# A change to a kernel

A Trainium2 kernel in raw Bass. Each change is traced through the code before it is run; then its result is given, and at the end why.

## The inputs

From the reference program:

~~~python
D_MODEL = 1024
BATCH = 1
SEQ = 512
DEPTH = 2
SSM_WIDTH = D_MODEL // 2
SSM_GROUP = 16
SSM_GROUPS = SSM_WIDTH // SSM_GROUP
SSM_STATE = 64
POOL_WIDTH = D_MODEL // 2
POOL_WINDOWS = (2, 4, 8, 16)
POOL_GROUP = POOL_WIDTH // len(POOL_WINDOWS)
HEAD_DIM = 64
N_HEADS = (D_MODEL // 2) // HEAD_DIM
N_KV_HEADS = 2
GQA_GROUP = N_HEADS // N_KV_HEADS
ATTN_WIDTH = N_HEADS * HEAD_DIM
KV_WIDTH = N_KV_HEADS * HEAD_DIM
BRANCH_WIDTH = D_MODEL // 2
N_BRANCH = 3
CMP_BLOCK = 32
CMP_STRIDE = 16
CMP_HIDDEN = 256
SEL_BLOCK = 64
SEL_TOP = 16
WINDOW = 512
Q_BLOCK = 64
ROPE_THETA = 10000.0
FF_HIDDEN = -(-8 * D_MODEL // (3 * 256)) * 256
DEEPNORM_ALPHA = (2 * DEPTH) ** 0.25
DEEPNORM_BETA = (8 * DEPTH) ** -0.25
LN_EPS = 1e-5
NEG = -1e30
IN_SIZES = (SSM_WIDTH, POOL_WIDTH, ATTN_WIDTH) + (KV_WIDTH,) * 6 + (3 * N_HEADS, N_BRANCH * D_MODEL)
IN_WIDTH = sum(IN_SIZES)
IN_OFFSETS = tuple(sum(IN_SIZES[:i + 1]) for i in range(len(IN_SIZES) - 1))
~~~

The reference program's inputs, by name, type and shape:

~~~text
x: float32 [1, 512, 1024]
positions: int32 [1, 512]
w_in: float32 [2, 1024, 5400]
ssm_a_re: float32 [2, 32, 64]
ssm_a_im: float32 [2, 32, 64]
ssm_log_dt: float32 [2, 32]
ssm_b_re: float32 [2, 32, 64, 16]
ssm_b_im: float32 [2, 32, 64, 16]
ssm_c_re: float32 [2, 32, 16, 64]
ssm_c_im: float32 [2, 32, 16, 64]
ssm_d: float32 [2, 512]
ssm_w_glu: float32 [2, 512, 1024]
pool_w: float32 [2, 4, 128, 128]
pool_scale: float32 [2, 512]
cmp_pos: float32 [2, 2, 32, 64]
cmp_w1: float32 [2, 2, 2048, 256]
cmp_b1: float32 [2, 2, 256]
cmp_w2: float32 [2, 2, 256, 64]
w_branch: float32 [2, 3, 512, 1024]
w_out: float32 [2, 1024, 1024]
ln_g: float32 [2, 2, 1024]
ln_b: float32 [2, 2, 1024]
ffn_w_in: float32 [2, 1024, 5632]
ffn_w_out: float32 [2, 2816, 1024]
~~~

## The kernel

This version passes the check below. Parts that the changes do not touch are left out, as marked.

~~~python
import math
from contextlib import ExitStack
import numpy as np
import concourse.bass as bass
from concourse import mybir
D, S, L, P = 1024, 512, 2, 128
KD = D // P
FF = 2816
KF = FF // P
HD, CH, NCMP, CSTR = 64, 256, 31, 16
NP = 32
SG, SC, SN = 32, 16, 64
TAP, NCH = 8, S // 8
GP = SG // 2
# ... lines 15 to 18 left out
GELU_A, GELU_B = 0.044715, math.sqrt(2.0 / math.pi)
# ... lines 20 to 30 left out
OQ0 = OB1 + 6
# ... lines 32 to 36 left out
NSLAB = OG + NG
# ... lines 38 to 54 left out
def build_program(nc, wstream, w1s, smalls, norms, consts, xin, pos, out):
# ... lines 56 to 60 left out
    ADD, SUB, MUL, MAX, MIN = ALU.add, ALU.subtract, ALU.mult, ALU.max, ALU.min
    scr_u = nc.dram_tensor("scratch_u", (4, SC, 8, TAP, NCH), f32).ap()
    scr_y = nc.dram_tensor("scratch_y", (4, SC, TAP, 8, NCH), f32).ap()
    scr_k = nc.dram_tensor("scratch_k", (4, SC, 8, 2 * P), f32).ap()
    base = -(-nc.sbuf_base // 32) * 32
    used = {}
    def place(name, at, shape, dt=f32):
        n = 1
        for d in shape[1:]:
            n *= d
        used[name] = (at, at + n)
        return nc.alloc_sbuf_tensor_at(name, shape, dt, offset=base + 4 * at)
# ... lines 73 to 88 left out
    big_at = top[0]
# ... lines 90 to 95 left out
    w1 = place("w1", big_at, [P, 2, 16 * CH])
    nsh = place("nsh", big_at + 8192, [P, 4, S], f32r)
    nsl = place("nsl", big_at + 10240, [P, 4, S], f32r)
    plh = place("plh", big_at + 12288, [P, 4, S], f32r)
    pll = place("pll", big_at + 14336, [P, 4, S], f32r)
    glh = place("glh", big_at + 16384, [P, 4, S], f32r)
    gll = place("gll", big_at + 18432, [P, 4, S], f32r)
    upool = place("upool", big_at + 20480, [P, 4, S])
    ys_at = top[0]
    ysh = own("ysh", [P, 4, S], f32r)
    ysl = own("ysl", [P, 4, S], f32r)
    mgh = place("mgh", ys_at, [P, KD, S], f32r)
# ... lines 108 to 119 left out
    gq = own("gq", [P, 4, 24])
# ... lines 121 to 125 left out
    pa = place("pa", big_at + 8192, [P, 10, S])
    at = big_at + 8192 + 10 * S
    def more(name, shape):
        nonlocal at
        t = place(name, at, shape)
        at += -(-int(np.prod(shape[1:])) // 8) * 8
        return t
    eph = more("eph", [P, 2, GP, NCH])
    r8m = more("r8m", [P, GP, NCH])
    lam = more("lam", [P, 2, 9, GP])
    php = more("php", [P, 2, 9, GP])
    coef = more("coef", [P, 2, GP])
    rp = more("rp", [P, 9, GP])
# ... lines 139 to 148 stand in the diff
    srot = more("srot", [P, 2, 4, NCH])
    gsc = more("gsc", [P, 2, 4, NCH])
    y8 = more("y8", [P, 8, NCH])
    assert at <= big_at + 6144
    yfm = place("yfm", big_at + 6144, [P, 4, S])
    at = xf_at
    vmat = more("vmat", [P, 2, 4, TAP * SC])
    vt = more("vt", [P, 2, 4, P])
    wmat = more("wmat", [P, 2, 4, 9 * SC])
    u8 = more("u8", [P, 8, NCH])
    assert at <= xf_at + 4096
    at = big_at + 8192
    toep_b = more("toep_b", [P, 8, P])
    wmat_b = more("wmat_b", [P, 2, 4, 9 * SC])
# ... lines 163 to 175 stand in the diff
    zb = more("zb", [P, 2, 16, 2, NCMP])
    assert at <= ys_at + 4096
    hid = place("hid", big_at + 20480 + 1024, [P, 4, 2 * NCMP])
    hgt = place("hgt", big_at + 20480 + 1280, [P, 4, 2 * NCMP])
    hidt = place("hidt", big_at + 20480 + 1536, [P, CH])
    rt1 = place("rt1", big_at + 20480 + 512, [P, S])
    rt2 = place("rt2", big_at + 20480 + 1024, [P, S])
    at = big_at + 12288
    prob = more("prob", [P, 3, 2, S])
    probt = more("probt", [P, 2, 2, S])
    pct = more("pct", [2 * NP, S])
    pc_b = more("pc_b", [P, 4, 2, NP])
    qraw_b = more("qraw_b", [P, S])
    qsh_b = more("qsh_b", [P, S])
    qraw_a = place("qraw_a", big_at + 11776, [P, S])
    qsh_a = place("qsh_a", big_at + 3584, [P, S])
    pc_a = place("pc_a", big_at + 10880, [P, 4, 2, NP])
    qraws = (qraw_a, qraw_b)
    qt1 = place("qt1", used["toep"][0] + S, [P, S])
    assert at <= big_at + 20480
# ... lines 196 to 201 left out
    tg2 = place("tg2", big_at + 20480, [P, 2, S])
# ... lines 203 to 206 left out
    ft = place("ft", ys_at, [P, 2, S])
    fa = place("fa", ys_at + 1024, [P, 2, S])
    fb = place("fb", ys_at + 2048, [P, 2, S])
    ctx = ExitStack()
    with ctx:
        ps = ctx.enter_context(nc.psum_tensor("ps", [P, 8, S], f32))
        def sem(name):
            return ctx.enter_context(nc.semaphore(name))
        raw_loaded = [sem("raw_loaded_even"), sem("raw_loaded_odd")]
        hi_ready, lo_ready, slab_done = sem("hi_ready"), sem("lo_ready"), sem("slab_done")
        act_out_freed, dve_out_freed = sem("act_out_freed"), sem("dve_out_freed")
        x_in = [sem("x_in_%d" % g) for g in range(4)]
        x_hi, x_ready = sem("x_hi"), sem("x_ready")
        consts_in, small_in = sem("consts_in"), sem("small_in")
        w1_in = [sem("w1_keys_in"), sem("w1_values_in")]
        rope_arg, rope_done = sem("rope_arg"), sem("rope_done")
        toep_zero = sem("toep_zero")
        qgate_psum, qgate_copied, qgate_tok, qgate_tanh = (sem(n) for n in ("qgate_psum", "qgate_copied", "qgate_tok", "qgate_tanh"))
        krot_psum, krot_done = sem("krot_psum"), sem("krot_done")
        vtok_psum, vtok_ready = sem("vtok_psum"), sem("vtok_ready")
        z_perm, z_ready = sem("z_perm"), sem("z_ready")
        z2_in = [sem("z2_keys_in"), sem("z2_values_in")]
        hid_tok, hid_copied, hid_psum, hid_biased, hid_ready = (
            sem(n) for n in ("hid_tok", "hid_copied", "hid_psum", "hid_biased", "hid_ready"))
        kc_psum, kc_ready = sem("kc_psum"), sem("kc_ready")
        masks_ready = sem("masks_ready")
        gelu_arg, gelu_tanh = sem("gelu_arg"), sem("gelu_tanh")
# ... lines 234 to 242 stand in the diff
        qrot_psum, q_shifted, q_ready = sem("qrot_psum"), sem("q_shifted"), sem("q_ready")
        cs_psum, cs_taken, cs_shift, cs_exp, cs_ready, cs_tpsum, cs_tready = (
            sem(n) for n in ("cs_psum", "cs_taken", "cs_shift", "cs_exp", "cs_ready", "cs_tpsum", "cs_tready"))
        s_psum, s_max, s_exp, s_ratio, p_first, p_second, s_tpsum, pt_first, pt_second, o_psum, o_hi, o_ready = (
            sem(n) for n in ("s_psum", "s_max", "s_exp", "s_ratio", "p_first", "p_second", "s_tpsum", "pt_first", "pt_second", "o_psum", "o_hi", "o_ready"))
        pool_ready, mix_psum, mix_hi, mix_ready = sem("pool_ready"), sem("mix_psum"), sem("mix_hi"), sem("mix_ready")
        glu_tanh, glu_raw, glu_hi, glu_ready = sem("glu_tanh"), sem("glu_raw"), sem("glu_hi"), sem("glu_ready")
        mg_tanh, mg_raw, mg_hi, mg_ready = sem("mg_tanh"), sem("mg_raw"), sem("mg_hi"), sem("mg_ready")
        t_psum, ln_var, ln_sd, ln_scalars, ln_first, ln_second, xt_psum, ln_x = (
            sem(n) for n in ("t_psum", "ln_var", "ln_sd", "ln_scalars", "ln_first", "ln_second", "xt_psum", "ln_x"))
        ff_tanh, ff_raw, ff_hi, ff_ready = sem("ff_tanh"), sem("ff_raw"), sem("ff_hi"), sem("ff_ready")
        out_done = sem("out_done")
# ... lines 255 to 274 left out
        def smv(name, *shape):
            a, b = SM[name]
            v = sm[:, a:b]
            if len(shape) == 2:
                v = v.rearrange("p (a b) -> p a b", a=shape[0])
            return v
        def cnv(name):
            a, b = CN[name]
            return cn[:, a:b]
        def par_c(name, j):
            return smv(name, GP, SC)[:, 4 * j:4 * j + 4, :]
        def over(tab, q, n, j):
            return tab[:, q, 0:n, 4 * j:4 * j + 4].rearrange("p t g -> p g t").unsqueeze(3).to_broadcast([P, 4, n, SC])
        def taps(x, n):
            return x.unsqueeze(2).to_broadcast([P, 4, n, SC])
        v4 = "p (g t c) -> p g t c"
        def bc(ap, axis, n):
            v = ap.unsqueeze(axis)
            shape = list(v.shape)
            shape[axis] = n
            return v.to_broadcast(shape)
# ... lines 296 to 312 left out
        def _(pool):
# ... lines 314 to 323 left out
            for j in range(4):
                pool.dma_start(scr_k[j, :, :, 0:P], toep[0:SC, :, :]).then_inc(k_zeroed, 16)
            def tt(o, a, b, op):
                return pool.tensor_tensor(o, a, b, op)
            def cmul(orr, oi, ar, ai, br, bi, t1, t2):
                tt(t1, ar, br, MUL)
                tt(t2, ai, bi, MUL)
                pool.drain()
                tt(orr, t1, t2, SUB)
                pool.drain()
                tt(t1, ar, bi, MUL)
                tt(t2, ai, br, MUL)
                pool.drain()
                return tt(oi, t1, t2, ADD)
            for l in range(L):
# ... lines 339 to 354 left out
                tt(lam[:, 1, :, :], php[:, 1, :, :], rp[:, :, :], MUL).then_inc(lam_ready, 1)
# ... lines 356 to 407 left out
        def _(pe):
# ... lines 409 to 491 left out
            ident = cnv("ident")
            for l in range(L):
                hl_ = l * (NSLAB // 2)
# ... lines 495 to 497 left out
                for i in range(2, NA1):
                    x_slab(hl_ + i // 2, i % 2, i % 2, act_out_freed, ao + (i + 1))
                pe.wait_ge(small_in, l * 16 + 16)
                wg = smv("wg", KD, 32)
# ... lines 502 to 506 left out
                for i in (2, 0, 1):
                    pe.wait_ge(act_out_freed, ao + 2 + 3)
                    pe.matmul(ps[:, 4 + i, :], cnv("rot"), pa[:, i, :], start=True, stop=True).then_inc(krot_psum, 1)
                pe.wait_ge(act_out_freed, ao + 2 + 6)
                for v in range(2):
                    for t in range(4):
                        m = pe.transpose(ps[:, 2 + v, P * t:P * t + P], pa[:, 4 + v, P * t:P * t + P], ident)
                    m.then_inc(vtok_psum, 1)
                def a2_slab(i):
                    x_slab(hl_ + (OA2 + i - i % 2) // 2, i % 2, i % 2, act_out_freed, ao + OA2 + (i + 1))
                pe.wait_ge(qgate_copied, l + 1)
                a2_slab(0)
                for t in range(4):
                    m = pe.matmul(ps[:, 7, 24 * t:24 * t + 24], gqt[:, P * t:P * t + P], cnv("sum4"), start=True, stop=True)
                m.then_inc(qgate_tok, 1)
                a2_slab(1)
                a2_slab(2)
                pe.wait_ge(z_ready, l * 2 + 2)
                pe.wait_ge(krot_done, l * 3 + 3)
                for j in range(2):
                    pe.wait_ge(w1_in[j], (l + 1) * 16)
                for t in range(16):
                    for j in range(2):
# ... lines 530 to 548 stand in the diff
                    pe.wait_ge(vt_ready, b + 1)
                    pe.wait_ge(u8_in[j], (l + 1) * 16)
                    if j:
                        pe.wait_ge(x_state_taken, b)
                    for q in range(2):
                        for g in range(8):
                            par, gp = g % 2, g // 2
                            m = pe.matmul(ps[64 * par:64 * par + 64, 1, (4 * q + gp) * NCH:(4 * q + gp + 1) * NCH],
                                          vt[:, q, gp, 64 * par:64 * par + 64], u8s[j][:, g, :], start=True, stop=True)
                    m.then_inc(x_state_psum, 1)
                def s5_outputs(b, j):
# ... lines 560 to 564 left out
                    tp, wm, u = toeps[j % 2], wmats[j % 2], u8s[j]
                    def o(gp, par):
                        return ps[:, 6 + par, gp * NCH:(gp + 1) * NCH]
                    for gp in range(4):
                        for par in range(2):
                            pe.matmul(o(gp, par), tp[:, 2 * gp + par, :], u[:, 2 * gp + par, :], start=gp == 0, stop=False)
                    for gp in range(4):
                        for q in range(2):
                            for par in range(2):
                                rows = slice(64 * par, 64 * par + 64)
                                m = pe.matmul(o(gp, par), wm[rows, q, gp, SC:9 * SC], hst[rows, q, gp, 0:NCH], start=False,
                                              stop=gp == 3 and q == 1)
# ... lines 577 to 592 stand in the diff
                for h in range(2):
                    for m2 in range(2):
                        pe.matmul(ps[64 * h:64 * h + 64, 6, 0:NCMP], w2[:, m2, :], hgt[:, m2, NCMP * h:NCMP * h + NCMP],
                                  start=m2 == 0, stop=m2 == 1)
                for h in range(2):
                    for m2 in range(2):
                        m = pe.matmul(ps[NP * h:NP * h + NCMP, 7, 0:HD], hgt[:, 2 + m2, NCMP * h:NCMP * h + NCMP], w2[:, 2 + m2, :],
# ... lines 600 to 614 stand in the diff
                        m = pe.matmul(ps[:, bank, 2 * NP * t:2 * NP * t + 2 * NP], q[:, P * t:P * t + P], kct[:, :], start=True, stop=True)
                    m.then_inc(cs_psum, 1)
                def compressed_turned(j):
                    pc = att_bufs(j)[2]
                    for t in range(4):
                        m = pe.transpose(ps[0:2 * NP, 3, P * t:P * t + P], pc[:, t, :, :].rearrange("p v n -> p (v n)"), ident)
                    m.then_inc(cs_tpsum, 1)
                def scores(i):
# ... lines 623 to 625 left out
                    for kv in range(2):
                        rows = slice(64 * kv, 64 * kv + 64)
                        pe.matmul(ps[:, sbank(i) + kv, 0:n], q[rows, P * t:P * t + P], kro[rows, br, 0:n], start=True, stop=False)
# ... lines 629 to 631 left out
                def turned(i):
# ... lines 633 to 635 left out
                    for k in range(t + 1):
                        for kv in range(2):
                            bank, at = turned_at(i, kv)
                            m = pe.transpose(ps[:, bank, at + P * k:at + P * k + P], prob[:, i % 3, kv, P * k:P * k + P], ident)
                    m.then_inc(s_tpsum, 1)
                def weighted(i):
# ... lines 642 to 653 left out
                    if br and t:
                        for t2 in range(t) if t == 1 else ():
                            pe.matmul(ps[:, 7, P * t2:P * t2 + P], vct[:, :], pct[:, P * t2:P * t2 + P], start=False, stop=False)
# ... lines 657 to 666 left out
                pe.wait_ge(lo_ready, l * NSLAB + (OQ0 + 4))
                pe.wait_ge(vt_ready, l * 4 + 4)
                products(4, (OQ0 + 1) % 2, [(k, k) for k in range(KD)], xh, xl).then_inc(slab_done, 1)
                pe.wait_ge(ka_copied, l * 4 + 4)
                pe.wait_ge(act_out_freed, ao + 2 + (OQ0 + 1))
                pe.matmul(ps[:, 2, :], cnv("rot"), qraw_a[:, :], start=True, stop=True).then_inc(qrot_psum, 1)
# ... lines 673 to 676 left out
                pe.wait_ge(act_out_freed, ao + (OQ0 + 4))
# ... lines 678 to 749 left out
        def _(act):
            def split_hi(h, c):
                act.wait_ge(raw_loaded[c % 2], (h + (c // 2 + 1)) * 16)
                act.wait_ge(slab_done, h * 2 + (c + 1))
                act.activation(whi[:, c % 2, :], raw[:, c % 2, :], ACT.Copy).then_inc(hi_ready, 1)
# ... lines 755 to 808 left out
            for l in range(L):
                hl_ = l * (NSLAB // 2)
                ao = l * ACT_OUTS
                def a1_split(i):
                    split_hi(hl_ + i // 2, i % 2 + 1)
                def a1_out(i):
                    slab_out(hl_ + i // 2, i % 2)
                    act.activation(pa[:, i, :], ps[:, i % 2 if i > 1 else 4 + i, :], ACT.Copy).then_inc(act_out_freed, 1)
                act.wait_ge(small_in, l * 16 + 16)
                act.activation(st[:, 0, :], smv("ldt"), ACT.Exp).then_inc(dt_ready, 1)
# ... lines 819 to 831 left out
                def load_z2(n, j):
                    act.wait_ge(z_perm, l * 2 + (n + 1))
                    for e in range(2):
                        for h in range(2):
                            act.dma_start(z2[64 * e:64 * e + 64, j, h, :], zpm[64 * h:64 * h + 64, j, e, :]).then_inc(z2_in[j], 16)
                act.wait_ge(qgate_psum, l + 1)
                act.activation(gqt[:, :], ps[:, 7, :], ACT.Copy).then_inc(qgate_copied, 1)
                load_z2(0, 1)
                act.wait_ge(vtok_psum, l * 2 + 2)
                act.activation(vtok[:, :, :, :].rearrange("p v t d -> p (v t d)"), ps[:, 2:4, :].rearrange("p b n -> p (b n)"), ACT.Copy)\
                   .then_inc(vtok_ready, 1)
                def a2_split(i):
                    split_hi(hl_ + (OA2 + i - i % 2) // 2, i % 2 + 1)
                def a2_out(i):
                    slab_out(hl_ + (OA2 + i - i % 2) // 2, i % 2)
# ... lines 847 to 849 left out
                    x.then_inc(act_out_freed, 1)
                def store_u(i):
                    act.wait_ge(act_out_freed, ao + 2 + (OA2 + i + 1))
                    act.dma_start(scr_u[i].rearrange("c g t n -> g c (t n)"), pa[:, 6 + i, :]).then_inc(u_stored, 16)
# ... lines 854 to 870 stand in the diff
                    rows = scr_k[j].rearrange("c g x -> (c g) x")
# ... lines 872 to 897 stand in the diff
                        act.wait_ge(y_stored, b * 16)
                    for par in range(2):
                        x = act.activation(y8[:, :, :].rearrange("p (g q) n -> p q g n", q=2)[:, par, :, :],
                                           ps[:, 6 + par, 0:4 * NCH].rearrange("p (g n) -> p g n", g=4), ACT.Copy)
# ... lines 902 to 905 left out
                def b1_split(i):
                    split_hi(hl_ + OB1 // 2, i)
                def u_out(i, n, bank):
                    slab_out(hl_, n)
                    act.activation(upool[:, i, :], ps[:, bank, :], ACT.Copy).then_inc(act_out_freed, 1)
                def gate_out(g, n, bank):
                    slab_out(hl_, n)
                    act.activation(gates[:, g, :], ps[:, bank, :], ACT.Tanh, scale=0.5).then_inc(act_out_freed, 1)
                def query_out(j, n, bank):
                    slab_out(hl_, n)
                    act.activation(att_bufs(j)[0][:, :], ps[:, bank, :], ACT.Copy, scale=SCALE).then_inc(act_out_freed, 1)
                def b1_out(i):
                    if i % 2 == 0:
                        u_out(i // 2, OB1 + i, 0)
# ... lines 920 to 959 stand in the diff
                store_y(l * 4 + 3, 3)
                def compressed_exp(j):
                    act.wait_ge(cs_shift, l * 4 + (j + 1))
                    pc = att_bufs(j)[2]
# ... lines 964 to 984 left out
                gate_out(3, OQ0 + 2, 6)
                act.wait_ge(y_stored, l * 64 + 64)
                for i in range(32):
# ... lines 988 to 1000 left out
                    if u % 2 == 0 and not (j == 3 and u == 2):
                        split_hi(hl_, n + 1 + (1 if j == 3 and u == 0 else 0))
                    if i < 30:
                        exps(i + 2)
                    if u == 1:
                        if j < 3:
                            query_out(j + 1, n, 6)
                        act.wait_ge(gelu_arg, l * 5 + j + 2)
                        act.activation(ygt[:, :], ygt[:, :], ACT.Tanh, scale=GELU_B).then_inc(gelu_tanh, 1)
# ... lines 1010 to 1020 left out
                for g in range(4):
                    act.wait_ge(mix_psum, l * 4 + (g + 1))
                    act.activation(plh[:, g, :], ps[:, 4 + g, :], ACT.Copy, scale=smv("psc")[:, g:g + 1]).then_inc(mix_hi, 1)
# ... lines 1024 to 1065 left out
        def _(dve):
# ... lines 1067 to 1071 left out
            def tt(o, a, b, op):
                return dve.tensor_tensor(o, a, b, op)
            def cmul(orr, oi, ar, ai, br, bi, t1, t2, conj=False, neg_i=False):
                tt(t1, ar, br, MUL)
                tt(t2, ai, bi, MUL)
                dve.drain()
                tt(orr, t1, t2, ADD if conj else SUB)
                dve.drain()
                tt(t1, ar, bi, MUL)
                tt(t2, ai, br, MUL)
                dve.drain()
                if neg_i:
                    return dve.scalar_tensor_tensor(oi, t1, -1.0, t2, MUL, SUB)
                return tt(oi, t1, t2, SUB if conj else ADD)
            def cmul4(orr, oi, ar, ai, br, bi, t, conj=False, taken=None):
# ... lines 1087 to 1093 left out
                tt(orr, t[0], t[1], ADD if conj else SUB)
                return tt(oi, t[2], t[3], SUB if conj else ADD)
            def to_phase(x, co, k):
                dve.tensor_scalar(k, x, 1.0 / (2 * math.pi), MAGIC, MUL, ADD)
# ... lines 1098 to 1100 left out
                for part in (TWO_PI_1, TWO_PI_2, TWO_PI_3):
                    dve.scalar_tensor_tensor(x, k, -part, x, MUL, ADD)
                    dve.drain()
                dve.tensor_scalar(x, x, PI_F, -PI_F, MIN, MAX)
                dve.drain()
# ... lines 1106 to 1119 stand in the diff
                    dve.bn_stats(lnst[:, t, 0, :], ps[:, tile_bank(0, t), :])
            def second_stats(n, t, done):
                if t < 3:
                    dve.wait_ge(t_psum, n * 3 + t + 1)
                else:
# ... lines 1125 to 1128 left out
            def variances(half):
                pair = slice(2 * half, 2 * half + 2)
                dve.drain()
                dve.tensor_scalar(lnrs[:, pair], lnmv[:, pair, 1], EPS / ALPHA ** 2, None, ADD).then_inc(ln_var, 1)
            def scalars(n, half):
                pair = slice(2 * half, 2 * half + 2)
# ... lines 1135 to 1138 left out
            def halves(n, half, g, rt, last):
                if last:
                    if g % 2:
                        dve.wait_ge(xt_psum, n * 8 + 4 * half + g + 1)
                        for m in range(2):
                            at = n % 2 * 16 + 2 * g + m
                            src = ps[:, turned_bank(half, g), 2 * P * m:2 * P * m + 2 * P].rearrange("p (t j) -> p t j", j=P)
                            x = dve.tensor_scalar(token_view(rt, half, g)[:, m, :, :], src, nrm[:, n // 2, at:at + 1], nrm[:, n // 2, at + 8:at + 9], MUL, ADD)
# ... lines 1147 to 1190 left out
            def signed_phases():
                to_phase(sin_t[:, :], cos_t[:, :], kro[:, 1, :])
                dve.tensor_scalar(sin_t[:, :], sin_t[:, :], cnv("sgn"), None, MUL).then_inc(rope_arg, 1)
                dve.tensor_copy(identb[:, :], cnv("ident")).then_inc(masks_ready, 1)
                dve.tensor_copy(identr[:, :], cnv("ident"))
                dve.tensor_copy(dmaskb[:, :], cnv("dmask")).then_inc(masks_ready, 1)
# ... lines 1197 to 1210 left out
            for l in range(L):
                hl_ = l * (NSLAB // 2)
                ao = l * ACT_OUTS
                def a1_lo(i):
                    split_lo(hl_ + i // 2, i % 2 + 1)
                dve.wait_ge(dt_ready, l + 1)
                are, aim = smv("are"), smv("aim")
# ... lines 1218 to 1227 left out
                dve.tensor_scalar(st[:, 5, :], lam[:, 0, 1, :], 1.0, None, SUB)
# ... lines 1229 to 1231 left out
                tt(st[:, 6, :], st[:, 6, :], st[:, 7, :], ADD)
                dve.drain()
                dve.reciprocal(st[:, 6, :], st[:, 6, :])
                cmul(st[:, 8, :], st[:, 9, :], are, aim, st[:, 5, :], lam[:, 1, 1, :], st[:, 10, :], st[:, 11, :], conj=True)
                dve.drain()
                tt(coef[:, 0, :], st[:, 8, :], st[:, 6, :], MUL)
                tt(coef[:, 1, :], st[:, 9, :], st[:, 6, :], MUL)
# ... lines 1239 to 1242 left out
                for n, i in enumerate((2, 0, 1)):
# ... lines 1244 to 1247 left out
                    if i < 2:
                        tt(kro[:, i, :], rt1[:, :], rt2[:, :], ADD).then_inc(krot_done, 1)
                    else:
                        v = "p (m e) -> p m e"
                        tt(zpm[:, 0, :, :].rearrange("p e m -> p m e"), rt1[:, :].rearrange(v, e=2), rt2[:, :].rearrange(v, e=2), ADD)\
                            .then_inc(krot_done, 1)
                    dve.drain()
                    if i == 2:
# ... lines 1256 to 1275 stand in the diff
                        dve.wait_ge(y_psum, b - 1)
                    wmat = wmats[j % 2]
                    t1, t2 = ta[:, :].rearrange(v4, g=4, c=SC), tb[:, :].rearrange(v4, g=4, c=SC)
# ... lines 1279 to 1307 stand in the diff
                    g4 = slice(4 * j, 4 * j + 4)
                    dve.drain()
                    if j == 0:
                        dve.wait_ge(eph_ready, l + 1)
                    dve.wait_ge(x_state_psum, b + 1)
                    xs = [ps[:, 1, 4 * NCH * q:4 * NCH * (q + 1)] for q in range(2)]
                    er, ei = (eph[:, q, g4, :].rearrange("p g n -> p (g n)") for q in range(2))
                    sr, si = (srot[:, q, :, :].rearrange("p g n -> p (g n)") for q in range(2))
                    temps = [x[:, a:a + 256] for x in (ta, tb) for a in (0, 256)]
                    cmul4(sr, si, er, ei, xs[0], xs[1], temps, conj=True, taken=x_state_taken)
                    dve.drain()
                    for q in range(2):
                        dve.tensor_tensor_scan(gsc[:, q, :, :].rearrange("p g n -> p (g n)"), r8m[:, g4, :].rearrange("p g n -> p (g n)"),
                                               srot[:, q, :, :].rearrange("p g n -> p (g n)"), 0.0, MUL, ADD)
                    dve.drain()
                    if j:
                        dve.wait_ge(y_psum, b)
# ... lines 1325 to 1334 stand in the diff
                    dve.tensor_scalar(kct[rows, NP * h:NP * h + NCMP], ps[rows, 6, 0:NCMP], 0.5, None, MUL)
                for h in range(2):
# ... lines 1337 to 1360 stand in the diff
                        dve.wait_ge(qrot_psum, l + 1)
                    else:
                        dve.wait_ge(q_shifted, l * 192 + 64 * j)
                    tt(qt1[:, :], q[:, :], cos_t[:, :], MUL)
                    tt(q_shift[:, :], q_shift[:, :] if j else ps[:, 2, :], sin_t[:, :], MUL)
                    dve.drain()
                    tt(q[:, :], qt1[:, :], q_shift[:, :], ADD).then_inc(q_ready, 1)
# ... lines 1368 to 1370 left out
                def over_heads(name):
                    return cnv(name).rearrange("p (t n) -> p t n", n=NP).unsqueeze(2).to_broadcast([P, 4, 2, NP])
                def compressed_in(j, bank):
                    dve.wait_ge(cs_psum, l * 4 + (j + 1))
                    pc = att_bufs(j)[2]
                    tt(pc[:, :, :, :], ps[:, bank, 0:8 * NP].rearrange("p (t v n) -> p t v n", v=2, n=NP), over_heads("cadd"), ADD).then_inc(cs_taken, 1)
# ... lines 1377 to 1382 left out
                def compressed_scale(j):
                    pc = att_bufs(j)[2]
                    dve.wait_ge(cs_exp, l * 4 + (j + 1))
                    dve.tensor_reduce(sc, pc[:, :, :, :].rearrange("p t v n -> p (t v) n"), AX.X, ADD)
# ... lines 1387 to 1389 left out
                    tt(al.rearrange("p (t v) -> p t v", v=2), sc.rearrange("p (t v) -> p t v", v=2), gq[:, :, 6 * j:6 * j + 4:3], MUL)
# ... lines 1391 to 1399 left out
                def scale(i):
# ... lines 1401 to 1406 left out
                    tt(rat, rat, gq[:, t, 6 * j + 1 + br:6 * j + 5 + br:3], MUL).then_inc(s_ratio, 1)
# ... lines 1408 to 1412 left out
                def gelu_in(j):
# ... lines 1414 to 1419 left out
                    tt(ygt[:, :], ygt[:, :], y, MUL).then_inc(gelu_arg, 1)
                def gelu_out(j):
                    dve.wait_ge(gelu_tanh, l * 5 + (j + 2))
                    dve.scalar_tensor_tensor(ygt[:, :], ygt[:, :], 1.0, yfm[:, j, :], ADD, MUL).then_inc(ygelu_ready, 1)
# ... lines 1424 to 1466 left out
                with dve.Fori(0, NGL // 2) as i:
                    h = hl_ + OGL // 2 + i
                    for c in range(2):
                        split_lo(h, c + 1)
                        dve.wait_ge(glu_tanh, l * 4 + i * 2 + (c + 1))
                        dve.scalar_tensor_tensor(gv[:, :], gt[:, :], 1.0, ps[:, 2 * c, :], ADD, MUL).then_inc(glu_raw, 1)
# ... lines 1473 to 1482 left out
                for c in range(2 * NC):
# ... lines 1484 to 1489 left out
                    if q in (0, 1):
# ... lines 1491 to 1494 left out
                        dve.scalar_tensor_tensor(dst[:, :, :].rearrange(flat), gates[:, gate:gate + 2, :].rearrange(flat), 1.0,
                                                 ps[:, 2 * q:2 * q + 2, :].rearrange(flat), ADD, MUL).then_inc(dve_out_freed, 2)
                    if q == 4:
                        slab_out(h, c)
                        dve.wait_ge(mg_tanh, l * 4 + pr + 2)
                        dve.scalar_tensor_tensor(tmp[:, :, :].rearrange(flat), tg2[:, :, :].rearrange(flat), 1.0,
                                                 ps[:, 2:4, :].rearrange(flat), ADD, MUL).then_inc(dve_out_freed, 4)
# ... lines 1502 to 1539 left out
def packed(v):
# ... lines 1541 to 1546 left out
    for l in range(L):
# ... lines 1548 to 1583 left out
        def by_tokens(w):
            rows = w.reshape(-1, 2, P, 2, 4, P).transpose(3, 0, 2, 1, 4, 5)
# ... lines 1586 to 1608 left out
    dsk = np.zeros((L, P, SG), f)
# ... lines 1610 to 1664 left out
~~~

## The check

Each version is built for the chip and then run in the instruction-level simulator with its race detector on. The run must end, and the outputs must be finite and agree with the reference within bounds. A version can fail by a data race, a semaphore race, a deadlock, NaN or inf, wrong values, a read of memory that it has not written, or a refusal by the build. The simulator fills memory that was never written with NaN and refuses most reads of bytes that still belong to an earlier tile.

## Change 1, to the kernel above

~~~diff
--- before.py
+++ after.py
@@ -139,10 +139,10 @@
     st = more("st", [P, 16, GP])
     u8_c = more("u8_c", [P, 8, NCH])
     hst = more("hst", [P, 2, 4, NCH + 1])
-    bch = more("bch", [P, 2, 4, SC])
     ta = more("ta", [P, 576])
     tb = more("tb", [P, 576])
     gqt = place("gqt", at, [P, S])
+    bch = place("bch", at, [P, 2, GP, SC])
     at += S
     assert at <= big_at + 20480, at - big_at
     at = big_at + 4096
@@ -163,13 +163,12 @@
     u8_b = more("u8_b", [P, 8, NCH])
     assert at <= big_at + 8192 + 6 * S
     vmat_b = place("vmat_b", big_at + 2048, [P, 2, 4, TAP * SC])
-    bch_b = place("bch_b", big_at + 3072, [P, 2, 4, SC])
     u8_d = place("u8_d", big_at + 8192 + 6 * S, [P, 8, NCH])
-    vmats, bchs = (vmat, vmat_b), (bch, bch_b)
+    vmats = (vmat, vmat_b)
     toeps, wmats, u8s = (toep, toep_b), (wmat, wmat_b), (u8, u8_b, u8_c, u8_d)
     ygt = place("ygt", used["toep"][0], [P, S])
     kam = place("kam", ys_at, [SC, 8, P])
-    skip = place("skip", ys_at + 1024, [SC, 8, SC])
+    skip = place("skip", ys_at + 1024, [SC, SG, SC])
     at = ys_at
     zpm = more("zpm", [P, 2, 2, S // 2])
     z2 = more("z2", [P, 2, 2, S // 2])
@@ -234,9 +233,10 @@
         dt_ready, angle_ready, sincos_ready = (sem(n) for n in ("dt_ready", "angle_ready", "sincos_ready"))
         lam_ready, eph_ready = (sem(n) for n in ("lam_ready", "eph_ready"))
         u_stored, u8_in = sem("u_stored"), [sem("u8_in_%d" % j) for j in range(4)]
-        mats_even_ready, vt_psum, vt_ready, ka_psum, ka_copied, ka_ready, k_stored, k_zeroed = (
-            sem(n) for n in ("mats_even_ready", "vt_psum", "vt_ready", "ka_psum", "ka_copied", "ka_ready", "k_stored", "k_zeroed"))
+        mats_even_ready, vt_psum, vt_ready, ka_psum, ka_copied, skip_ready, k_stored, k_zeroed = (
+            sem(n) for n in ("mats_even_ready", "vt_psum", "vt_ready", "ka_psum", "ka_copied", "skip_ready", "k_stored", "k_zeroed"))
         mats_ready = [mats_even_ready, sem("mats_odd_ready")]
+        vmat_ready = sem("vmat_ready")
         toep_in = [sem("toep_in_even"), sem("toep_in_odd")]
         x_state_psum, x_state_taken, h_ready, y_psum, y8_ready, y_stored, yfm_in = (sem(n) for n in ("x_state_psum", "x_state_taken", "h_ready", "y_psum", "y8_ready", "y_stored", "yfm_in"))
         ygelu_ready, ys_hi, ys_ready = sem("ygelu_ready"), sem("ys_hi"), sem("ys_ready")
@@ -530,19 +530,26 @@
                         m = pe.matmul(ps[64 * j:64 * j + 2 * NCMP, 6, 0:CH], zb[:, j, t, :, :].rearrange("p h n -> p (h n)"),
                                       w1[:, j, t * CH:t * CH + CH], start=t == 0, stop=t == 15)
                 m.then_inc(hid_tok, 1)
-                def s5_mats(b, j):
+                def s5_turn(b, j):
                     if j:
-                        pe.wait_ge(ka_copied, b)
-                    pe.wait_ge(mats_ready[j % 2], l * 2 + (j // 2 + 1))
+                        pe.wait_ge(vt_ready, b)
+                    pe.wait_ge(vmat_ready, b + 1)
                     for q in range(2):
                         for g in range(4):
                             m = pe.transpose(ps[:, 4 + q, P * g:P * g + P], vmats[j % 2][:, q, g, :], ident)
                     m.then_inc(vt_psum, 1)
+                def s5_kernels(b, j):
+                    if j:
+                        pe.wait_ge(ka_copied, b)
+                    pe.wait_ge(mats_ready[j % 2], l * 2 + (j // 2 + 1))
                     for g in range(4):
                         for q in range(2):
                             for par in range(2):
                                 rows = slice(64 * par, 64 * par + 64)
-                                m = pe.matmul(ps[0:SC, 2 + par, P * g:P * g + P], bchs[j % 2][rows, q, g, :], wmats[j % 2][rows, q, g, 0:P],
+                                if q:
+                                    pe.matmul(ps[0:SC, 2 + par, P * g:P * g + SC], skip[:, 8 * j + 2 * g + par, :], ident[0:SC, 0:SC],
+                                              start=False, stop=False)
+                                m = pe.matmul(ps[0:SC, 2 + par, P * g:P * g + P], bch[rows, q, 4 * j + g, :], wmats[j % 2][rows, q, g, 0:P],
                                               start=q == 0, stop=q == 1)
                     m.then_inc(ka_psum, 1)
                 def s5_states(b, j):
@@ -577,16 +584,18 @@
                     m.then_inc(y_psum, 1)
                 def b1_slab(i):
                     x_slab(hl_ + OB1 // 2, i, 0, act_out_freed, ao + OB1 + i + 2)
-                pe.wait_ge(vtok_ready, l + 1)
-                s5_mats(l * 4, 0)
+                a2_slab(3)
                 pe.wait_ge(qgate_tanh, l + 1)
                 pe.wait_ge(hid_copied, l + 1)
-                a2_slab(3)
                 for i in range(2):
                     for j in range(2):
                         rows = slice(64 * j, 64 * j + 2 * NCMP)
                         m = pe.transpose(ps[:, 6 + j, 2 * NCMP * i:2 * NCMP * i + 2 * NCMP], hidt[rows, P * i:P * i + P], ident[rows, rows])
                 m.then_inc(hid_psum, 1)
+                s5_turn(l * 4, 0)
+                pe.wait_ge(vtok_ready, l + 1)
+                pe.wait_ge(skip_ready, l + 1)
+                s5_kernels(l * 4, 0)
                 b1_slab(0)
                 pe.wait_ge(hid_ready, l + 1)
                 w2 = smv("w2", 4, HD)
@@ -600,15 +609,16 @@
                                       start=m2 == 0, stop=m2 == 1)
                 m.then_inc(kc_psum, 1)
                 s5_states(l * 4, 0)
+                s5_turn(l * 4 + 1, 1)
                 b1_slab(1)
-                s5_mats(l * 4 + 1, 1)
                 for j in range(3):
                     s5_outputs(l * 4 + j, j)
                     s5_states(l * 4 + j + 1, j + 1)
                     b1_slab(2 * j + 2)
+                    s5_kernels(l * 4 + j + 1, j + 1)
                     if j < 2:
                         b1_slab(2 * j + 3)
-                        s5_mats(l * 4 + j + 2, j + 2)
+                        s5_turn(l * 4 + j + 2, j + 2)
                 def compressed_scores(j, bank):
                     q = att_bufs(j)[0]
                     for t in range(4):
@@ -854,17 +864,18 @@
                 def load_u(i):
                     act.wait_ge(u_stored, l * 64 + (16 * i + 16))
                     act.dma_start(u8s[i][:, :, :], scr_u[i].rearrange("c g t n -> t (c g) n")).then_inc(u8_in[i], 16)
-                def s5_mats(b):
+                def s5_turned(b):
                     act.wait_ge(vt_psum, b + 1)
                     act.activation(vt[:, :, :, :].rearrange("p q g n -> p (q g n)"), ps[:, 4:6, :].rearrange("p b n -> p (b n)"), ACT.Copy)\
                        .then_inc(vt_ready, 1)
+                def s5_kernels(b):
                     act.wait_ge(ka_psum, b + 1)
                     for par in range(2):
                         x = act.activation(kam[:, :, :].rearrange("p (g q) n -> p q g n", q=2)[:, par, :, :],
                                            ps[0:SC, 2 + par, :].rearrange("p (g n) -> p g n", g=4), ACT.Copy)
                     x.then_inc(ka_copied, 1)
                 def store_k(b, j):
-                    act.wait_ge(ka_ready, b + 1)
+                    act.wait_ge(ka_copied, b + 1)
                     act.dma_start(scr_k[j, :, :, P:2 * P], kam[:, :, :]).then_inc(k_stored, 16)
                 def load_toep(b, j):
                     act.wait_ge(k_stored, b * 16 + 16)
@@ -872,26 +883,25 @@
                     src = bass.AP(tensor=rows.tensor, offset=rows.offset + SC, ap=[[SC, TAP], [2 * P, SC * 8], [1, P]])
                     act.dma_start(toeps[j % 2][:, :, :], src).then_inc(toep_in[j % 2], 16)
                 a2_split(0)
+                load_z2(1, 0)
                 a2_out(0)
+                a2_split(1)
                 store_u(0)
-                load_z2(1, 0)
-                a2_split(1)
                 act.wait_ge(qgate_tok, l + 1)
                 act.activation(gq[:, :, :].rearrange("p t c -> p (t c)"), ps[:, 7, 0:96], ACT.Tanh, scale=0.5).then_inc(qgate_tanh, 1)
                 a2_out(1)
+                a2_split(2)
                 load_u(0)
                 store_u(1)
-                a2_split(2)
                 a2_out(2)
+                a2_split(3)
                 load_u(1)
                 store_u(2)
-                a2_split(3)
                 act.wait_ge(hid_tok, l + 1)
                 for j in range(2):
                     rows = slice(64 * j, 64 * j + 2 * NCMP)
                     x = act.activation(hidt[rows, :], ps[rows, 6, 0:CH], ACT.Copy)
                 x.then_inc(hid_copied, 1)
-                s5_mats(l * 4)
                 def s5_outputs(b, j):
                     act.wait_ge(y_psum, b + 1)
                     if j:
@@ -920,40 +930,44 @@
                     else:
                         gate_out(i // 2, OB1 + i, 0)
                 a2_out(3)
-                load_u(2)
-                store_u(3)
-                b1_split(1)
-                act.wait_ge(k_zeroed, 64)
-                store_k(l * 4, 0)
                 act.wait_ge(hid_psum, l + 1)
                 b1 = smv("b1")
                 for i in range(4):
                     x = act.activation(hid[:, i, :], ps[:, 6 + i // 2, 2 * NCMP * (i % 2):2 * NCMP * (i % 2) + 2 * NCMP], ACT.Identity, bias=b1[:, i:i + 1])
                 x.then_inc(hid_biased, 1)
+                b1_split(1)
+                s5_turned(l * 4)
                 act.wait_ge(gelu_arg, l * 5 + 1)
                 act.activation(hgt[:, :, :], hgt[:, :, :], ACT.Tanh, scale=GELU_B).then_inc(gelu_tanh, 1)
-                load_u(3)
-                load_toep(l * 4, 0)
+                s5_kernels(l * 4)
+                load_u(2)
+                store_u(3)
+                act.wait_ge(k_zeroed, 64)
+                store_k(l * 4, 0)
                 b1_out(0)
                 b1_split(2)
+                load_toep(l * 4, 0)
+                s5_turned(l * 4 + 1)
+                load_u(3)
                 b1_out(1)
                 b1_split(3)
-                s5_mats(l * 4 + 1)
-                store_k(l * 4 + 1, 1)
                 for j in range(3):
                     b = l * 4 + j
                     s5_outputs(b, j)
                     store_y(b, j)
-                    load_toep(b + 1, j + 1)
                     if j < 2:
                         b1_out(2 * j + 2)
                         b1_split(2 * j + 4)
+                    else:
+                        query_out(0, OQ0, 0)
+                        split_hi(hl_, OQ0 + 2)
+                    s5_kernels(b + 1)
+                    store_k(b + 1, j + 1)
+                    load_toep(b + 1, j + 1)
+                    if j < 2:
                         b1_out(2 * j + 3)
                         b1_split(2 * j + 5)
-                        s5_mats(b + 2)
-                        store_k(b + 2, j + 2)
-                query_out(0, OQ0, 0)
-                split_hi(hl_, OQ0 + 2)
+                        s5_turned(b + 2)
                 u_out(3, OQ0 + 1, 4)
                 split_hi(hl_, OQ0 + 3)
                 s5_outputs(l * 4 + 3, 3)
@@ -1106,14 +1120,6 @@
                 dve.scalar_tensor_tensor(co, x, -1.0, x, MUL, MAX)
                 dve.drain()
                 return dve.tensor_scalar(co, co, -1.0, math.pi / 2, MUL, ADD)
-            def gelu(y, t, n):
-                tt(t, y, y, MUL)
-                dve.drain()
-                dve.tensor_scalar(t, t, GELU_A, 1.0, MUL, ADD)
-                dve.drain()
-                tt(t, t, y, MUL).then_inc(gelu_arg, 1)
-                dve.wait_ge(gelu_tanh, n + 1)
-                return dve.scalar_tensor_tensor(t, t, 1.0, y, ADD, MUL)
             def first_stats(done):
                 dve.wait_ge(slab_done, done)
                 for t in range(4):
@@ -1256,20 +1262,21 @@
                         dve.memset(tiny[:, 0:1], 0.0).then_inc(z_perm, 1)
                 def a2_lo(i):
                     split_lo(hl_ + (OA2 + i - i % 2) // 2, i % 2 + 1)
+                def input_blocks():
+                    dve.drain()
+                    t1, t2 = ta[:, 0:256].rearrange("p (g c) -> p g c", g=GP), tb[:, 0:256].rearrange("p (g c) -> p g c", g=GP)
+                    cmul(bch[:, 0, :, :], bch[:, 1, :, :], bc(coef[:, 0, :], 2, SC), bc(coef[:, 1, :], 2, SC),
+                         smv("bre", GP, SC), smv("bim", GP, SC), t1, t2)
                 def input_mats(b, j):
                     dve.drain()
                     if j > 1:
-                        dve.wait_ge(ka_psum, b - 1)
+                        dve.wait_ge(vt_psum, b - 1)
                     if j == 1:
                         dve.wait_ge(hid_tok, l + 1)
-                    vmat, bch = vmats[j % 2], bchs[j % 2]
-                    t1, t2 = ta[:, 0:64].rearrange("p (g c) -> p g c", g=4), tb[:, 0:64].rearrange("p (g c) -> p g c", g=4)
-                    cmul(bch[:, 0, :, :], bch[:, 1, :, :], bc(coef[:, 0, 4 * j:4 * j + 4], 2, SC), bc(coef[:, 1, 4 * j:4 * j + 4], 2, SC),
-                         par_c("bre", j), par_c("bim", j), t1, t2)
-                    dve.drain()
+                    vmat, g4 = vmats[j % 2], slice(4 * j, 4 * j + 4)
                     t1, t2 = ta[:, 0:512].rearrange(v4, g=4, c=SC), tb[:, 0:512].rearrange(v4, g=4, c=SC)
                     cmul(vmat[:, 0, :, :].rearrange("p g (t c) -> p g t c", c=SC), vmat[:, 1, :, :].rearrange("p g (t c) -> p g t c", c=SC),
-                         over(lam, 0, 8, j), over(lam, 1, 8, j), taps(bch[:, 0, :, :], 8), taps(bch[:, 1, :, :], 8), t1, t2)
+                         over(lam, 0, 8, j), over(lam, 1, 8, j), taps(bch[:, 0, g4, :], 8), taps(bch[:, 1, g4, :], 8), t1, t2).then_inc(vmat_ready, 1)
                 def output_mats(b, j):
                     dve.drain()
                     if j > 1:
@@ -1279,29 +1286,26 @@
                     cmul(wmat[:, 0, :, :].rearrange("p g (t c) -> p g t c", c=SC), wmat[:, 1, :, :].rearrange("p g (t c) -> p g t c", c=SC),
                          over(lam, 0, 9, j), over(lam, 1, 9, j), taps(par_c("cre", j), 9), taps(par_c("cim", j), 9), t1, t2, neg_i=True)\
                         .then_inc(mats_ready[j % 2], 1)
-                def skips(j):
-                    tt(skip[:, :, :], bc(cnv("ident")[0:SC, 0:SC], 1, 8), bc(smv("dsk")[0:SC, 8 * j:8 * j + 8], 2, SC), MUL)
-                    dve.drain()
-                def add_skip(b):
-                    dve.wait_ge(ka_copied, b + 1)
-                    tt(kam[:, :, 0:SC], kam[:, :, 0:SC], skip[:, :, :], ADD).then_inc(ka_ready, 1)
-                a2_lo(0)
-                input_mats(l * 4, 0)
-                a2_lo(1)
-                dve.wait_ge(qgate_tanh, l + 1)
-                dve.tensor_scalar(gq[:, :, :].rearrange("p t c -> p (t c)"), gq[:, :, :].rearrange("p t c -> p (t c)"), 1.0, 0.5, ADD, MUL)
-                for j in (1, 0):
+                def skips():
+                    tt(skip[:, :, :], bc(cnv("ident")[0:SC, 0:SC], 1, SG), bc(smv("dsk")[0:SC, :], 2, SC), MUL).then_inc(skip_ready, 1)
+                def add_positions(j):
                     dve.wait_ge(z2_in[j], (l + 1) * 64)
                     for a in range(2):
                         x = tt(zb[:, j, 8 * a:8 * a + 8, :, :], z2[:, j, :, 8 * a:8 * a + 8 * NCMP].rearrange("p h (n t) -> p t h n", t=8),
                                smv("pos")[:, 16 * j + 8 * a:16 * j + 8 * a + 8].unsqueeze(2).unsqueeze(3).to_broadcast([P, 8, 2, NCMP]), ADD)
                     x.then_inc(z_ready, 1)
+                a2_lo(0)
+                add_positions(1)
+                a2_lo(1)
+                add_positions(0)
                 a2_lo(2)
+                dve.wait_ge(qgate_tanh, l + 1)
+                dve.tensor_scalar(gq[:, :, :].rearrange("p t c -> p (t c)"), gq[:, :, :].rearrange("p t c -> p (t c)"), 1.0, 0.5, ADD, MUL)
+                skips()
+                input_blocks()
+                input_mats(l * 4, 0)
                 output_mats(l * 4, 0)
                 a2_lo(3)
-                skips(0)
-                add_skip(l * 4)
-                input_mats(l * 4 + 1, 1)
                 def b1_lo(i):
                     split_lo(hl_ + OB1 // 2, i)
                 def scan(b, j):
@@ -1325,10 +1329,19 @@
                     v3 = "p (g n) -> p g n"
                     cmul4(hst[:, 0, :, 1:NCH + 1], hst[:, 1, :, 1:NCH + 1], eph[:, 0, g4, :], eph[:, 1, g4, :], gsc[:, 0, :, :], gsc[:, 1, :, :],
                           [x.rearrange(v3, g=4) for x in temps]).then_inc(h_ready, 1)
+                def hidden_gelu():
+                    y, t = hid[:, :, :], hgt[:, :, :]
+                    dve.wait_ge(hid_biased, l + 1)
+                    tt(t, y, y, MUL)
+                    dve.drain()
+                    dve.tensor_scalar(t, t, GELU_A, 1.0, MUL, ADD)
+                    dve.drain()
+                    tt(t, t, y, MUL).then_inc(gelu_arg, 1)
+                    dve.wait_ge(gelu_tanh, l * 5 + 1)
+                    dve.scalar_tensor_tensor(t, t, 1.0, y, ADD, MUL).then_inc(hid_ready, 1)
+                hidden_gelu()
                 b1_lo(1)
-                dve.wait_ge(hid_biased, l + 1)
-                gelu(hid[:, :, :], hgt[:, :, :], l * 5).then_inc(hid_ready, 1)
-                output_mats(l * 4 + 1, 1)
+                input_mats(l * 4 + 1, 1)
                 dve.wait_ge(kc_psum, l + 1)
                 for h in range(2):
                     rows = slice(HD * h, HD * h + HD)
@@ -1337,24 +1350,14 @@
                     rows = slice(NP * h, NP * h + NCMP)
                     x = dve.tensor_scalar(vct[rows, HD * h:HD * h + HD], ps[rows, 7, 0:HD], 0.5, None, MUL)
                 x.then_inc(kc_ready, 1)
-                b1_lo(2)
-                scan(l * 4, 0)
-                b1_lo(3)
-                input_mats(l * 4 + 2, 2)
-                skips(1)
-                add_skip(l * 4 + 1)
-                output_mats(l * 4 + 2, 2)
-                for j in range(3):
-                    scan(l * 4 + j + 1, j + 1)
-                    b1_lo(2 * j + 4)
-                    if j == 0:
-                        input_mats(l * 4 + 3, 3)
-                    if j == 1:
-                        output_mats(l * 4 + 3, 3)
+                for j in range(4):
+                    scan(l * 4 + j, j)
+                    b1_lo(2 * j + 2)
+                    if j < 3:
+                        output_mats(l * 4 + j + 1, j + 1)
+                        b1_lo(2 * j + 3)
                     if j < 2:
-                        b1_lo(2 * j + 5)
-                        skips(j + 2)
-                        add_skip(l * 4 + j + 2)
+                        input_mats(l * 4 + j + 2, j + 2)
                 def rope(j):
                     q, q_shift, _ = att_bufs(j)
                     if j == 0:
~~~

### Trace

1. The diff, in order.
   - Placement: `bch` becomes `[P, 2, GP, SC]` at the address of `gqt`. `bch_b` goes, and `ta`, `tb`, `gqt` slide down 128 floats.
   - `skip` grows to `[SC, SG, SC]` at `ys_at + 1024`.
   - Semaphores: `ka_ready` becomes `skip_ready`, and `vmat_ready` is new.
   - PE: `s5_mats` splits into `s5_turn` (banks 4, 5) and `s5_kernels` (banks 2, 3) with an added skip matmul. `a2_slab(3)`, turns and kernels move.
   - ACT: `s5_turned`/`s5_kernels` split. `load_z2(1, 0)`, `load_u`, `store_u`, `store_k`, `load_toep` and `query_out(0, OQ0, 0)` move.
   - DVE: `gelu` is folded into `hidden_gelu`. `input_blocks`, one-time `skips` and `add_positions` appear, `add_skip` goes, and the matrices are reordered.

2. Space, in floats after `big_at`. `pa` ends at 8192+5120=13312, eph 15360, r8m 16384, lam 16672, php 16960, coef 16992, rp 17136, st 17392, u8_c 17904, hst 18424, ta 19000, tb 19576. `gqt` and `bch` fill 19576 to 20088, since 2·16·16=512=S. The assertion limit is 20480, so 392 floats (1568 bytes) remain.

3. Can `bch` overwrite live `gqt`? PE reads `gqt` in the `sum4` matmuls, whose last one increments `qgate_tok`. ACT waits for it before `qgate_tanh`, and DVE runs `dve.wait_ge(qgate_tanh, l + 1)` before `input_blocks()`. In layer 1 ACT rewrites `gqt` after `qgate_psum`, a PE event behind layer 0's `s5_kernels`. DVE's last `bch` read precedes `vmat_ready`, which PE consumed. `qraw_b` (18176 to 18688) and `qsh_b` (to 19200) miss `bch`.

4. `skip` occupies `ys_at`+1024 to 1536, which is exactly `z2[:, 0]`. Its DMA writes are complete by `dve.wait_ge(z2_in[0], ...)`. The last reader is `add_positions(0)`, on DVE; `a2_lo(2)` and the `gq` update then precede the write in `skips()`. No printed drain separates them, where the old order had the one in `output_mats`. This is a write after a read on one engine. The Trainium skill's VectorE page reports stale reads for a same-engine read after write and calls this queue strict FIFO. The later write has two instructions between it and the read. A corruption would need a write to overtake an older read stream, and two whole instructions stand before it. A residual doubt about the detector remains.

5. `kam` covers `ys_at` to +1024, the old `zpm`. ACT writes it after `ka_psum`; PE waited `skip_ready`, which DVE raised after both `z2_in` waits, so the loads from `zpm` are finished. `zb` starts at 2048, clear of `skip`.

6. Skip arithmetic. For g=0, par=0: q=0 has start=True over columns 0 to 127 of bank 2. Then comes skip (16×16 diagonal) over columns 0 to 15 with start=False, then q=1 with stop. Bank 3 is the same for par=1. The next start in a bank comes only at g=1, after g=0 is final. For j=3, g=3, par=1 the index is 24+6+1=31, the last group. `kam`'s `(g q)` order puts group 2g+par in bank 2+par, so the diagonal meets its own group. The product is the transposed diagonal, hence the same values as `add_skip`. Operands are fp32, start at partition 0, and the output is 16 partitions.

7. Is there a row-tile bank collision? For par=1 the skip matmul uses partitions 0 to 15 and its neighbour uses 64 to 127, both writing bank 3, quadrant 0. The Trainium skill's PSUM page measured collisions between different row tiles of one tiling mode. Here the contractions are 16 and 64 rows, hence of different tile sizes, and the tensor page says matmuls start and complete in program order. The measured case is therefore not this one, yet AWS's general sentence does cover different row tiles. This stays the main hardware risk and is not settled as a failure.

8. Deadlock, first trips. ACT: `load_z2(1, 0)` needs `z_perm` 2l+2, raised in DVE's rotation block before `a2_lo(0)`. DVE: `add_positions(1)` needs the earlier `load_z2(0, 1)`. PE: `a2_slab(2)` needs `a2_split(1)` and `a2_lo(1)`, both ahead of the `qgate` waits. `a2_slab(3)` needs count `ao + OA2 + 4`, reached by `a2_out(1)`, plus `a2_lo(2)`, which precedes DVE's `qgate_tanh` wait. `hid_psum` then releases ACT's bias and DVE's `hidden_gelu`; ACT's `s5_turned(0)` needs only `s5_turn`, already fed by `vmat_ready`=1. `b1_slab(0)` needs `a2_out(3)`, which has run.

9. Middle trip, j=0 of the PE loop. `s5_outputs(0)` needs `scan(0)` and toep 0. `s5_states(1)` needs `vt_ready`=2 from `s5_turned(1)`, issued before `b1_out(1)`. `b1_slab(2)` needs `b1_out(1)` and `b1_lo(2)`. `s5_kernels(1)` needs `output_mats(1)`, which follows `b1_lo(2)`. ACT then does `b1_out(2)`, kernels, store, toep. `input_mats(2)` waits `vt_psum` ≥ 1, so `vmat` is free. `output_mats(2)` waits `y_psum` ≥ 1, after kernels(0) and outputs(0) read `wmat`.

10. Last trip, j=2. `b1_slab(6)` is slab OQ0; ACT takes `query_out(0, OQ0, 0)` and splits OQ0+2 before `s5_kernels(3)`. `output_mats(3)` waits `y_psum` ≥ 2, reached at j=1. `b1_lo(7)` uses `b1_split(7)` from ACT's j=1. Nothing waits backwards. `qraw_a` (11776 to 12288) is `pa[:, 7]`, whose store finished before `load_u(1)`.

11. Reused buffers. `s5_turn(b)` follows `vt_ready` ≥ b, freeing banks 4, 5. ACT overwrites `vt` after `vt_psum`, which PE raises after `s5_states(b-1)`. Banks 2, 3 are guarded by `ka_copied` and `vtok_ready`. `kam` is rewritten after `load_toep` waited `k_stored`. Each `load_u(i)` precedes `store_u(i+1)`, so the counts 16, 32, 48, 64 cannot be filled by a later store. `u8_d` replaces `pa[:, 6]` only at count 64.

12. `vmat_b` still waits for `hid_tok` before touching the w1 area. `hid_tok` also closes its read of `zb`. Banks 6, 7: the key and value matmuls follow `hid_ready`, and `s5_outputs(0)` follows `h_ready`, which DVE raises after its `kct`/`vct` reads.

13. Forecast. No certain fault emerges. The riskiest new accesses are the skip matmul in bank 3 beside a different row tile, closed as far as possible by PE's program-order completion, and `skip` over `z2[:, 0]`, closed by DVE's FIFO order. Both doubts point to a race report if one comes. The likelier result is a pass.

Verdict before the run: it passes the check (chance of passing: 63 in 100).

### Result

The version failed with a data race.

~~~text
RaceCondition: Single-core race (core 0)
WRITE(skip_116) without proper synchronization with prior op READ(z2_118) which is DVE instruction #76, but this WRITE is only synchronized with DVE instructions through #72.
Prior Instruction I-10500 : DVE TensorTensor wait:S[z2_keys_in]>=64 out=[dt.float32@zb_119_set:[[1984, 128], [1, 496]]] in=[dt.float32@z2_118_set:[[1024, 128], [1, 8], [256, 2], [8, 31]], dt.float32@sm_76_set+2136:[[2168, 128], [1, 8], [0, 2], [0, 31]]] op=AluOpType.add 
Current Instruction I-10506 : DVE TensorTensor out=[dt.float32@skip_116_set:[[512, 16], [1, 512]]] in=[dt.float32@cn_78_set:[[730, 16], [0, 32], [1, 16]], dt.float32@sm_76_set+1072:[[2168, 16], [1, 32], [0, 16]]] op=AluOpType.mult  update:S[skip_ready]++1
~~~

## Trying a fix

Step 4 found this overlap and dismissed it on queue order. The message confirms it: `skips()` writes `skip` (I-10506) over the `z2` that `add_positions(0)` reads (I-10500, DVE #76), synchronized only through #72. A drain at the head of `skips()` supplies the missing completion.

~~~diff
--- before.py
+++ after.py
@@ -1288,4 +1288,5 @@
                         .then_inc(mats_ready[j % 2], 1)
                 def skips():
+                    dve.drain()
                     tt(skip[:, :, :], bc(cnv("ident")[0:SC, 0:SC], 1, SG), bc(smv("dsk")[0:SC, :], 2, SC), MUL).then_inc(skip_ready, 1)
                 def add_positions(j):
~~~

The drain waits for both `add_positions` calls before `skip` is written, in both layers. No count or address moves, and it waits on no other engine, so no deadlock arises. The other new DVE buffer writes, in `input_blocks`, `input_mats`, `output_mats` and `scan`, already follow drains. What remains is a later fault that this stop hid, chiefly in the skip matmul or the moved transfers; a pass is likelier. Chance of passing: 81 in 100.

The patched version passed the check.

The pass confirms that a completed drain before the `skip` write satisfies the detector; the patched version was not run on a chip. The patch cures the ordering and keeps every part of the change. Calling `skips()` after `input_blocks()` should also mend it, since that function already opens with `dve.drain()`; that order was not run.

## Why change 1 failed

The rule, from the message: for this detector, queue order on the Vector engine does not order a write after an earlier read. Before the change the smaller `skip` began at the same address, and the drain opening `output_mats` protected it; the change puts `skips()` before the next printed drain, the one that opens `input_blocks`.

The added drain is a real ordering. On a chip, the Trainium skill's PSUM page calls the queue strict FIFO, and the `gq` op also stands between, so likely only the checker objects.

The trace in hindsight. Step 4 had the right pair and the missing drain, then closed on "two whole instructions stand before it", which argues about the datapath. It noted "A residual doubt about the detector" without resolving it, and step 13 again called the access "closed by DVE's FIFO order". The strict FIFO statement that step 4 credits to the VectorE page is the PSUM page's.

Step 7 rightly leaves the skip matmul open, but step 13 calls it "closed as far as possible by PE's program-order completion", which that order does not do. Matmuls that start and complete in program order can still overlap, and AWS's sentence on the PSUM page leaves the synchronization of different row tiles to software. The patched version keeps that skip matmul in bank 3, and its simulator pass does not settle the chip.

To carry over. When a change enlarges or moves an aliased buffer's write on the Vector engine, find the drain or completion wait between the last read of the old tenant and the new write. For this race detector, FIFO order and intervening instructions do not replace it.
